# A change to a kernel

A Trainium2 kernel in raw Bass. Each change is traced through the code before it is run; then its result is given, and at the end why.

## The inputs

From the reference program:

~~~python
D_MODEL = 1024
BATCH = 1
SEQ = 512
DEPTH = 1
MEM_TOKENS = 256
D_FF = 2816
NORM_EPS = 1e-6
GDN_HEADS = 4
GDN_HEAD_DIM = 128
GDN_WIDTH = GDN_HEADS * GDN_HEAD_DIM
GDN_CONV = 4
GDN_CHUNK = 64
MOBA_HEADS = 4
MOBA_HEAD_DIM = 64
MOBA_WIDTH = MOBA_HEADS * MOBA_HEAD_DIM
MOBA_BLOCK = 256
MOBA_TOPK = 3
MOBA_Q_BLOCK = 128
MEM_HEADS = 4
MEM_HEAD_DIM = 64
MEM_WIDTH = MEM_HEADS * MEM_HEAD_DIM
D_MIX = GDN_WIDTH + MOBA_WIDTH + MEM_WIDTH
IN_SPLITS = (GDN_WIDTH, GDN_WIDTH, GDN_WIDTH, GDN_WIDTH, GDN_HEADS, GDN_HEADS,
             MOBA_WIDTH, MOBA_WIDTH, MOBA_WIDTH, MEM_WIDTH)
kernel_name = "hymba_gdn_moba_macaron_layer"
_drawn_inputs = setup_inputs
def setup_inputs(seed: int = 0) -> dict:
    key = jax.random.key(seed)
    ks = jax.random.split(key, 24)
    f32 = jnp.float32
    L = DEPTH
    d_in = sum(IN_SPLITS)
    def dense(k, fan_in, fan_out):
        return jax.random.normal(k, (L, fan_in, fan_out), f32) * fan_in ** -0.5
    def gain(k, n):
        return 1.0 + 0.02 * jax.random.normal(k, (L, n), f32)
    dt = jnp.exp(jax.random.uniform(ks[8], (L, GDN_HEADS), f32, math.log(1e-3), math.log(1e-1)))
    return {
        "x": jax.random.normal(ks[0], (BATCH, SEQ, D_MODEL), f32),
        "mem": jax.random.normal(ks[1], (BATCH, MEM_TOKENS, D_MODEL), f32),
        "ffn1_norm": gain(ks[2], D_MODEL),
        "ffn1_w_gate": dense(ks[3], D_MODEL, D_FF),
        "ffn1_w_up": dense(ks[4], D_MODEL, D_FF),
        "ffn1_w_down": dense(ks[5], D_FF, D_MODEL),
        "mix_norm": gain(ks[6], D_MODEL),
        "w_in": dense(ks[7], D_MODEL, d_in),
        "gdn_conv_w": jax.random.normal(ks[9], (L, GDN_CONV, 3 * GDN_WIDTH), f32) * GDN_CONV ** -0.5,
        "gdn_a_log": jnp.log(jax.random.uniform(ks[10], (L, GDN_HEADS), f32, 1.0, 16.0)),
        "gdn_dt_bias": dt + jnp.log(-jnp.expm1(-dt)),
        "gdn_out_norm": gain(ks[11], GDN_HEAD_DIM),
        "moba_q_norm": gain(ks[12], MOBA_HEAD_DIM),
        "moba_k_norm": gain(ks[13], MOBA_HEAD_DIM),
        "mem_norm": gain(ks[14], D_MODEL),
        "w_mem_kv": dense(ks[15], D_MODEL, 2 * MEM_WIDTH),
        "mem_q_norm": gain(ks[16], MEM_HEAD_DIM),
        "mem_k_norm": gain(ks[17], MEM_HEAD_DIM),
        "w_out": dense(ks[18], D_MIX, D_MODEL),
        "ffn2_norm": gain(ks[19], D_MODEL),
        "ffn2_w_gate": dense(ks[20], D_MODEL, D_FF),
        "ffn2_w_up": dense(ks[21], D_MODEL, D_FF),
        "ffn2_w_down": dense(ks[22], D_FF, D_MODEL),
    }
def setup_inputs(seed=0):
    import zlib
    import numpy as np
    out = dict(_drawn_inputs(seed))
    spreads = {}
    factors = {'ffn1_norm': 5.773,
     'mix_norm': 4.022,
     'gdn_out_norm': 20.352,
     'moba_q_norm': 196.241,
     'moba_k_norm': 144.86,
     'mem_norm': 32.981,
     'mem_q_norm': 27.458,
     'mem_k_norm': 33.616,
     'ffn2_norm': 34.517}
    for name, (base, spread) in spreads.items():
        noise = np.random.default_rng([zlib.crc32(name.encode()), seed]).standard_normal(out[name].shape)
        drawn = base * np.exp(spread * noise) if base else spread * noise
        out[name] = __import__('jax').numpy.asarray(drawn.astype(out[name].dtype))
    for name, factor in factors.items():
        out[name] = (out[name] * factor).astype(out[name].dtype)
    return out
~~~

## The kernel

This version passes the check below. Parts that the changes do not touch are left out, as marked.

~~~python
from contextlib import ExitStack
import concourse.bass as bass
from concourse import mybir
F32 = mybir.dt.float32
F32R = mybir.dt.float32r
ALU = mybir.AluOpType
ACT = mybir.ActivationFunctionType
AX = mybir.AxisListType
P = 128
T = 512
NC_ = T // P
D = 1024
KD = D // P
M = 256
MC = M // P
FG = 2816 // 256
H = 4
DH = 64
# ... lines 19 to 22 left out
U_FIRST, U_MEM = 0, 2
# ... lines 24 to 29 left out
U_SECOND = [4, U_FFN[1] + 2]
# ... lines 31 to 34 left out
HALF = T // 2
K2 = KD // 2
PIECE = 512
SLOTS = RING * 4
CLASSIC = 3
# ... lines 40 to 44 left out
LATE = (0, FAST - 1)
(T_B11, T_1, T_3, T_2, T_B21, T_B22, T_4) = range(7)
C_ID, C_UP, C_ONE, C_NEG, C_LEV = 0, P, 2 * P, 3 * P, 4 * P
# ... lines 48 to 54 stand in the diff
S_MQ, S_MK, S_CQ, S_CK = S_OG + 1, S_OG + 2, S_OG + 3, S_OG + 4
S_ALOG = S_OG + 5
S_DT = S_ALOG + H
S_N = S_DT + H
def build(nc, stream, fast_stream, x_in, mem_in, ab_in, small_in, const_in, out):
    with ExitStack() as ctx:
        arena_bytes = 208 * 1024
        arena = ctx.enter_context(nc.sbuf_tensor("arena", [P, (arena_bytes - 600) // 4], F32))
        base = (nc.sbuf_base - arena_bytes + 600 + 255) // 256 * 256
        cursor = [base]
        def place(name, shape, dt=F32, at=None):
            size = 4
            for n in shape[1:]:
                size *= n
            if at is None:
                at = cursor[0]
                cursor[0] += (size + 31) // 32 * 32
            return nc.alloc_sbuf_tensor_at(name, shape, dt, offset=at), at, at + (size + 31) // 32 * 32
        def operand(name, at):
            hi, _, low_at = place(f"{name}_hi", [P, K2, HALF], F32R, at=at)
            lo, _, _ = place(f"{name}_lo", [P, K2, HALF], F32R, at=low_at)
# ... lines 76 to 79 left out
        x, _, _ = place("x", [P, KD, T])
        ahi, a_hi0, _ = place("ahi", [P, KD, T], F32R)
        alo, a_lo0, _ = place("alo", [P, KD, T], F32R)
        raw, _, _ = place("raw", [P, RAW, 2048])
        whi, whi_at, _ = place("whi", [P, RING, 2048], F32R)
        wlo, wlo_at, _ = place("wlo", [P, RING, 2048], F32R)
        rbc, _, _ = place("rbc", [P, T])
        cst, _, _ = place("cst", [P, C_N])
        small, _, _ = place("small", [P, S_N])
        rtm, _, _ = place("rtm", [P, 3, NC_])
        rmem, _, _ = place("rmem", [P, 2, MC])
        msq_, _, _ = place("stat_mean", [P, 48])
        root, _, _ = place("stat_root", [P, 48])
        newt, _, _ = place("stat_newton", [P, 48])
        inv0, _, _ = place("stat_inv", [P, 48])
        rqk, _, _ = place("rqk", [P, 8, NC_])
        ratt, _, _ = place("ratt", [P, 6, NC_, 2])
# ... lines 97 to 102 stand in the diff
        rowinv, _, _ = place("rowinv", [P, 4])
        cursor[0] = (cursor[0] + 255) // 256 * 256
        mid = cursor[0]
        qkv, _, _ = place("qkv", [P, 12, T])
        z, z_at, _ = place("z", [P, H, T])
        mq, _, _ = place("mq", [P, 2, T])
        mk, _, _ = place("mk", [P, 2, T])
        cq, cq_at, _ = place("cq", [P, 2, T])
        mv, _, _ = place("mv", [P, NC_, M])
        ck, _, _ = place("ck", [P, 2, M])
        cv, _, _ = place("cv", [P, MC, M])
        kt, kt_at, _ = place("kt", [P, NC_, H, P])
        pt, pt_at, _ = place("pt", [P, NC_, H, P])
        xt, xt_at, _ = place("xt", [P, NC_, H, P])
        dec, dec_at, _ = place("dec", [P, H, P])
        at_, at_at, _ = place("at", [P, 2, H, P])
        abr, _, _ = place("abr", [P, MV], at=dec_at)
        abhi, _, nxt = place("abhi", [P, MV], F32R, at=at_at)
# ... lines 121 to 130 stand in the diff
        bm, xn = ([place(f"{n}{pair}", [P, 2, H, DH], at=(kt_at + two, whi_at + slot)[pair] + i * one)[0]
                   for pair in range(2)] for i, n in enumerate(("bm", "xn")))
        ty = [place(f"ty{pair}", [P, 2, T], at=(pt_at + two, whi_at + slot + two)[pair])[0] for pair in range(2)]
        mem_prob = [place(f"mem_prob{i}", [P, M], at=(spare if i < 2 else xt_at + two + one) + i % 2 * M * 4)[0]
                    for i in range(4)]
        mem_ptr, _, _ = place("mem_ptr", [P, 2, MC, P], at=xt_at + two)
        decs = [dec, dec, dec, place("dec3", [P, H, P], at=whi_at + slot + two)[0]]
        prob = [place(f"prob{i}", [P, T], at=a_hi0 + i * one)[0] for i in range(4)]
        ptr = [place(f"ptr{i}", [P, 2, NC_, P], at=wlo_at + slot + i * two)[0] for i in range(2)]
        rsb, _, nxt = place("rsb", [P, H, P], at=a_lo0)
        vsb, _, nxt = place("vsb", [P, H, P], at=nxt)
        state, _, _ = place("state", [P, 2, H, P], at=nxt)
        gbuf, _, nxt = place("gbuf", [P, 2, T], at=mid)
        hhi, _, nxt = place("hhi", [P, 4, T], F32R, at=nxt)
        hlo, _, nxt2 = place("hlo", [P, 4, T], F32R, at=nxt)
        sqx, _, _ = place("sqx", [P, KD, T], at=z_at)
        memx, _, nxt = place("memx", [P, KD, M], at=kt_at)
        memhi, _, nxt = place("memhi", [P, KD, M], F32R, at=nxt)
        memlo, _, nxt = place("memlo", [P, KD, M], F32R, at=nxt)
        memsq, _, _ = place("memsq", [P, KD, M], at=cq_at)
        warm, _, _ = place("warm", [P, T], F32R, at=mid)
        msum, _, _ = place("msum", [P, M], at=at_at + 3 * M * 4)
        p6_at = nxt2
        mksq, _, nxt2 = place("mksq", [P, 2, M], at=nxt2)
        ck_rows, _, _ = place("ck_rows", [P, MC, M], at=spare)
        assert nxt2 <= z_at
        ahi2, _, _ = place("ahi2", [P, KD, T], F32R, at=kt_at)
        alo2, _, _ = place("alo2", [P, KD, T], F32R, at=z_at)
        sqx2, _, nxt2 = place("sqx2", [P, KD, T], at=mid + 2 * T * 4)
        sum2_hi, sum2_lo, ones_r = (place(f"sum2_{i}", [P, T], F32R, at=nxt2 - (KD - i) * T * 4)[0] for i in (1, 2, 7))
        x_hi, x_lo, x_sq = (ahi, ahi, ahi2), (alo, alo, alo2), (sqx, sqx, sqx2)
        p6, _, nxt2 = place("p6", [P, 2, HALF], at=p6_at)
        u2, _, nxt2 = place("u2", [P, 2, HALF], at=nxt2)
# ... lines 164 to 173 left out
        psum = [ctx.enter_context(nc.psum_tensor(f"bank{i}", [P, T], F32)) for i in range(8)]
        ident, upper = cst[:, C_ID:C_ID + P], cst[:, C_UP:C_UP + P]
# ... lines 176 to 181 left out
        def heads(bank):
            return psum[bank][:, :].rearrange("p (h t) -> p h t", h=H)
# ... lines 184 to 220 left out
        def two(i):
# ... lines 222 to 230 left out
        def gcol(n, h, c):
            return gates[:, n, h * NC_ + c:h * NC_ + c + 1]
# ... lines 233 to 242 left out
        w_hi, w_lo, w_used = sem("w_hi"), sem("w_lo"), sem("w_used")
# ... lines 244 to 264 left out
        p_done, p_evac, conv_done, qkv_ready = sem("p_done"), sem("p_evac"), sem("conv_done"), sem("qkv_ready")
# ... lines 266 to 270 left out
        g_dve, g_act, g_pe = sem("g_dve"), sem("g_act"), sem("g_pe")
        gates_ready, rqk_ready, ratt_ready = sem("gates_ready"), sem("rqk_ready"), sem("ratt_ready")
# ... lines 273 to 276 left out
        mkbc_ps, mk_ready = sem("mkbc_ps"), sem("mk_ready")
        b_ready, bt_ps, y_ps, y_sb, xyx_ps, x_upd = (
            sem(n) for n in ("b_ready", "bt_ps", "y_ps", "y_sb", "xyx_ps", "x_upd"))
# ... lines 280 to 304 left out
        PREP_BANKS = [(4, 5, 6), (4, 5, 6), (0, 4, 6), (1, 5, 0)]
        CONV_BANKS, CK_BANK = (4, 5), 7
        T_BANK, Y_BANKS = 4, (5, 6)
        SCORE_BANKS, TURN_BANKS = (2, 3), (7, 0)
# ... lines 309 to 318 left out
        def _(sp):
            def part(u, c0, c1, done):
                sp.dma_start(raw[:, u % RAW, c0:c1], stream[u:u + 1, :, c0:c1].rearrange("o p n -> (o p) n")
                             ).then_inc(done, 16)
# ... lines 323 to 334 left out
            sp.dma_start(cst[:, 0:C_LEV], const_in[:, 0:C_LEV]).then_inc(cst_in, 16)
            sp.dma_start(cst[:, C_SEL:C_N], const_in[:, C_SEL:C_N]).then_inc(cst_in, 16)
# ... lines 337 to 340 left out
            sp.dma_start(cst[:, C_LEV:C_SEL], const_in[:, C_LEV:C_SEL]).then_inc(masks_in, 16)
# ... lines 342 to 382 left out
        def _(pool):
# ... lines 384 to 393 left out
            def piece_low(f, i, q):
                g = (0, 0, 0, 0, 1, 1, 1, 1, 0, 0, 0, 1, 1, 1)[q]
                src, at = (("raw", 3), ("sum", 0), ("sum", 1), ("sum", 2), ("raw", 3), ("sum", 0), ("sum", 1), ("sum", 2),
# ... lines 397 to 458 left out
        def _(act):
# ... lines 460 to 540 left out
            def pieces_high(f, i, q, n):
                pos = down_at(i) if q == 14 else piece_at(i, q)
                if i == FAST:
                    pos = LAST_DOWN
                    g, src, at = 2, "raw", 0
                    act.wait_ge(fast_in[2], 16 * ((FAST + 1) * f + FAST + 1))
                else:
                    g = 2 if q >= 14 else 0 if q in (0, 1, 2, 3, 8, 9, 10) else 1
                    src, at = {0: ("raw", 3), 1: ("sum", 0), 4: ("raw", 3), 5: ("sum", 0), 8: ("raw", 0), 10: ("sum", 3),
# ... lines 550 to 564 left out
                c0 = PIECE * at
# ... lines 566 to 685 left out
            def square(i):
                src = (cq, mq, mk)[i // 2][:, i % 2, :]
                act.wait_ge(p_evac, 16 + i + 1)
                if i >= 4:
                    act.wait_ge(sqa_used, i - 3)
                A.activation(sqa[:, i % 4, :], src, ACT.Square).then_inc(sqa_ready, 1)
# ... lines 692 to 694 left out
            def prep_decay(c):
                g = PREP_BANKS[c][0]
                act.wait_ge(dpre, c + 1)
                A.activation(decs[c][:], decs[c][:], ACT.Exp).then_inc(dexp, 1)
                A.activation(heads(g), heads(g), ACT.Exp).then_inc(eg_ready, 1)
            def prep_keys(c):
                act.wait_ge(prep_ps[3], c + 1)
                for h in range(H):
                    A.activation(kt[:, c, h, :], heads(PREP_BANKS[c][1])[:, h, :], ACT.Copy,
                                 scale=gcol(G_ET, h, c)).then_inc(kt_ready, 1)
            def prep_values(c):
                act.wait_ge(prep_ps[4], c + 1)
                for h in range(H):
                    A.activation(qkv[:, 8 + h, c * P:(c + 1) * P], heads(PREP_BANKS[c][2])[:, h, :],
                                 ACT.Copy, scale=gcol(G_IRK, h, c)).then_inc(bv_ready, 1)
# ... lines 710 to 750 left out
            def copy(p, e):
                n = p // 2 + 1
                act.wait_ge(pt_ps, n_turn(p) + e + 1)
                A.activation(ptr[p % 2][:, e, 0:n, :], heads(TURN_BANKS[e])[:, 0:n, :], ACT.Copy).then_inc(pt_sb, 1)
# ... lines 755 to 761 left out
            def scan_v(c):
# ... lines 763 to 765 left out
                A.activation(vsb[:], heads(SCAN_BANK), ACT.Copy).then_inc(v_sb, 1)
            def o_row_copy():
                act.wait_ge(o_rows, NC_ - 1)
                act.wait_ge(s_upd, 4 * (NC_ - 1))
                act.wait_ge(o_ps, NC_ - 1)
                A.activation(state[:, 0, 0:NC_ - 1, :], heads(STAT_BANK)[:, 0:NC_ - 1, :], ACT.Copy).then_inc(o_row_sb, 1)
            def silu_z(t):
                act.wait_ge(p_evac, 22 + t + 1)
                A.activation(z[:, t, :], z[:, t, :], ACT.Silu).then_inc(z_ready, 1)
            def scan_o(c):
                act.wait_ge(o_ps, c + 1)
                A.activation(qkv[:, 0:H, c * P:(c + 1) * P], heads(O_BANKS[c]), ACT.Copy).then_inc(o_sb, 1)
                A.activation(qkv[:, H:2 * H, c * P:(c + 1) * P], heads(O_BANKS[c]), ACT.Square).then_inc(o_sb, 1)
            sqrt(4, 32)
            weight_hi(U_IN + 8)
            act.wait_ge(g_dve, 1)
# ... lines 782 to 784 left out
            act.wait_ge(g_dve, 2)
# ... lines 786 to 793 left out
            act.wait_ge(g_dve, 4)
# ... lines 795 to 799 left out
            act.wait_ge(gates_ready, 1)
# ... lines 801 to 833 left out
            mem_weights(5, 1)
            level_copy(0, 5)
            mem_copy(4)
# ... lines 837 to 846 stand in the diff
            prep_keys(2)
            mem_copy(7)
            prep_keys(3)
# ... lines 850 to 921 left out
        def _(dve):
            V = nc.vector
            links = [0]
            def link(ins):
                links[0] += 1
                ins.then_inc(dve_chain, 1)
                dve.wait_ge(dve_chain, links[0])
            def mean(n, src, dst, scale):
                V.tensor_scalar(dst, src, scale, EPS, ALU.mult, ALU.add).then_inc(mean_ready, 1)
                dve.wait_ge(mean_ready, n + 1)
            def rsqrt(n, width, dst, done, c0=0):
# ... lines 933 to 938 left out
                V.scalar_tensor_tensor(out=dst, in0=t, scalar=1.5, in1=i0, op0=ALU.add,
                                       op1=ALU.mult).then_inc(done, 1)
            def x_low(stage, gain, d):
                dve.wait_ge(a_hi, KD * stage + d + 1)
                V.scalar_tensor_tensor(out=x_lo[stage][:, d, :], in0=x[:, d, :], scalar=col(gain + d),
                                       in1=x_hi[stage][:, d, :].bitcast(F32), op0=ALU.mult,
                                       op1=ALU.subtract).then_inc(a_lo, 1)
            def sum_tiles(sq, done):
                link(V.tensor_tensor(sq[:, 0:4, :], sq[:, 0:4, :], sq[:, 4:8, :], ALU.add))
                link(V.tensor_tensor(sq[:, 0:2, :], sq[:, 0:2, :], sq[:, 2:4, :], ALU.add))
                V.tensor_tensor(sq[:, 0, :], sq[:, 0, :], sq[:, 1, :], ALU.add).then_inc(done, 1)
# ... lines 950 to 968 left out
            def x_stat_wide(stage, n):
# ... lines 970 to 977 left out
                V.tensor_tensor(sum2_lo[:], wide, sum2_hi[:].bitcast(F32), ALU.subtract).then_inc(sum_ready, 1)
# ... lines 979 to 989 left out
            def part_lo(u, c0, c1, split, count, done):
                dve.wait_ge(split, count)
                V.tensor_tensor(wlo[:, u % RING, c0:c1], raw[:, u % RAW, c0:c1],
                                whi[:, u % RING, c0:c1].bitcast(F32), ALU.subtract).then_inc(done, 1)
            def mem_low(k0, k1):
                for k in range(k0, k1):
                    dve.wait_ge(mem_hi, k + 1)
                    V.scalar_tensor_tensor(out=memlo[:, k, :], in0=memx[:, k, :], scalar=col(S_GMEM + k),
                                           in1=memhi[:, k, :].bitcast(F32), op0=ALU.mult,
                                           op1=ALU.subtract).then_inc(mem_lo, 1)
# ... lines 1000 to 1034 left out
            def ck_scale():
                dve.wait_ge(ck_raw, MC)
                rows = ck_rows[:].rearrange("p c (h d) -> p (c h) d", h=H)
                V.tensor_tensor(rows, rows, rmk[:].rearrange("p c h -> p (c h)").unsqueeze(2).broadcast_to(
                    [P, MC * H, DH]), ALU.mult).then_inc(rmk_ready, 2)
# ... lines 1040 to 1063 left out
            def hidden_low(f, unit):
                n, b = 2 * FG * f + 2 * unit, 2 * (unit % 2)
                for a in range(2):
                    dve.wait_ge(h_hi, n + a + 1)
                    V.tensor_tensor(hlo[:, b + a, :], gbuf[:, a, :], hhi[:, b + a, :].bitcast(F32),
                                    ALU.subtract).then_inc(h_lo, 1)
# ... lines 1070 to 1074 left out
            def t_total(f, j):
# ... lines 1076 to 1081 left out
                elif j == T_2:
                    dve.wait_ge(w_used, U_SECOND[f] + 5)
# ... lines 1084 to 1088 left out
                V.tensor_tensor(t_source(f, j), a, b, ALU.subtract).then_inc(t_sum, 1)
            def t_low(f, j):
                dve.wait_ge(t_hi, 7 * f + j + 1)
                V.tensor_tensor(tt[f][j][1][:], t_source(f, j), tt[f][j][0][:].bitcast(F32),
                                ALU.subtract).then_inc(t_lo, 1)
# ... lines 1094 to 1112 left out
            def down_low(f, i):
                dve.wait_ge(f_hi, (BODY * FAST + 4) * f + down_at(i) + 4)
                c0 = 0
# ... lines 1116 to 1141 left out
            def fast_hidden_low(f, i):
                b = (i + CLASSIC) % 2
                for e in range(2):
                    dve.wait_ge(h_hi, 2 * FG * f + 2 * (i + CLASSIC) + e + 1)
                    V.tensor_tensor(quarters(hlo, b, e), two(e), quarters(hhi, b, e).bitcast(F32),
                                    ALU.subtract).then_inc(h_lo, 1)
# ... lines 1148 to 1151 left out
            def ffn(f):
                d0 = KD * FG * f
                gate_scale(f, 0)
                if f == 0:
                    dve.wait_ge(ab_hi, 1)
                    V.tensor_tensor(ablo[:], abr[:], abhi[:].bitcast(F32), ALU.subtract).then_inc(ab_lo, 1)
# ... lines 1158 to 1259 left out
            def evacuate(q, dst):
                dve.wait_ge(p_done, q + 1)
                V.tensor_tensor(dst, psum[in_bank(q)][:], rbc[:], ALU.mult).then_inc(p_evac, 1)
            def conv(q):
                o, i = psum[CONV_BANKS[q % 2]][:], cin[:, q % 2, :]
                dve.wait_ge(p_evac, q + 1)
# ... lines 1266 to 1290 left out
            def mv_evacuate(c):
# ... lines 1292 to 1297 left out
                V.tensor_scalar(gate_hc(G_B)[:, :, c], tile[:, M + H:MV], rtm[:, 1, c:c + 1], None,
                                ALU.mult).then_inc(p_evac, 1)
                links[0] += 2
# ... lines 1301 to 1306 stand in the diff
            rsqrt(4, 32, rqk[:].rearrange("p t c -> p (t c)"), rqk_ready)
            mv_evacuate(2)
            mv_evacuate(3)
            dve.wait_ge(p_evac, 16)
            dve.wait_ge(dve_chain, links[0])
            V.scalar_tensor_tensor(out=gate(G_NEG), in0=gate(G_A), scalar=-1.0, in1=gate(G_A), op0=ALU.mult,
                                   op1=ALU.min).then_inc(g_dve, 1)
# ... lines 1314 to 1318 left out
            V.reciprocal(gate(G_BETA), gate(G_EB)).then_inc(g_dve, 1)
            evacuate(16, cq[:, 0, :])
            dve.wait_ge(g_act, 4)
            link(V.scalar_tensor_tensor(out=gate(G_LN), in0=gate(G_A), scalar=0.0, in1=gate(G_LN), op0=ALU.max,
                                        op1=ALU.add))
            V.scalar_tensor_tensor(out=gate_hc(G_G), in0=gate_hc(G_LN), scalar=-1.0,
                                   in1=rowmax[:].unsqueeze(2).broadcast_to([P, H, NC_]), op0=ALU.mult,
# ... lines 1326 to 1333 stand in the diff
            link(V.tensor_tensor(gate(G_GK), gate(G_GK), gate(G_LB), ALU.add))
            rq = rqk[:, 0:H, :].rearrange("p h c -> p (h c)")
            rk = rqk[:, H:2 * H, :].rearrange("p h c -> p (h c)")
            link(V.tensor_tensor(gates[:, G_RKB, :], rk, gates[:, G_BETA, :], ALU.mult))
            link(V.tensor_scalar(gate(G_SR), gate(G_EG), -1.0, None, ALU.mult))
            link(V.tensor_tensor(gates[:, G_IRK, :], rk, msq_[:, 16:32], ALU.mult))
            link(V.tensor_tensor(gates[:, G_ET, :], rk, gates[:, G_ET, :], ALU.mult))
            link(V.tensor_tensor(gates[:, G_ET, :], gates[:, G_RKB, :], gates[:, G_ET, :], ALU.mult))
            V.tensor_scalar(rq, rq, float(P) ** -0.5, None, ALU.mult).then_inc(gates_ready, 1)
            def mem_norm():
                dve.wait_ge(sqa_used, 2)
                mean(5, psum[7][:, 32:48], msq_[:, 32:48], 1.0 / DH)
                rsqrt(5, 16, ratt[:, 4:6, :, :].rearrange("p t c e -> p (t c e)"), dve_chain, 32)
                links[0] += 1
                dve.wait_ge(dve_chain, links[0])
                r = ratt[:, 4:6, :, :].rearrange("p t c e -> p (t c e)")
# ... lines 1350 to 1366 stand in the diff
                dve.wait_ge(prep_ps[0], c + 1)
                if 1 <= c <= 2:
                    dve.wait_ge(at_ready, 2 * c)
                    dve.wait_ge(pt_ready, c)
                for h in range(H):
                    i = V.scalar_tensor_tensor(out=decs[c][:, h, :], in0=heads(PREP_BANKS[c][0])[:, h, :],
                                               scalar=gcol(G_GK, h, c), in1=negmask, op0=ALU.subtract, op1=ALU.add)
                i.then_inc(dpre, 1)
# ... lines 1375 to 1385 left out
            def prep_scores(c):
# ... lines 1387 to 1391 left out
                V.tensor_tensor(pt[:, c, :, :], heads(qb), decs[c][:], ALU.mult).then_inc(pt_ready, 1)
# ... lines 1393 to 1398 left out
            def level_zero(pair):
                dve.wait_ge(bt_ps, pair + 1)
                V.tensor_tensor(xn[pair][:].rearrange("p j h t -> p (j h) t"),
                                cst[:, C_IDC:C_IDC + DH].unsqueeze(1).broadcast_to([P, 2 * H, DH]),
                                psum[Y_BANKS[0]][:, :].rearrange("p (m t) -> p m t", m=2 * H),
                                ALU.subtract).then_inc(x_upd, 2)
            def level_update(pair, l):
                dve.wait_ge(xyx_ps, n_y(pair, l) + 1)
                if l < LAST:
                    dve.wait_ge(x_upd, n_x(pair, l))
                    for e in range(2):
                        x_e = xn[pair][:, :, e::2, :]
                        V.tensor_tensor(x_e, x_e, step(Y_BANKS[e]), ALU.subtract).then_inc(x_upd, 1)
# ... lines 1412 to 1440 left out
            def mem_scale(p, e):
                a = 2 * p + e
                scaled(a, mem_prob[a % 4][:, :])
# ... lines 1444 to 1450 left out
            def result_low(p):
                c, t = divmod(p, 2)
                dve.wait_ge(yb_hi, p + 1)
                V.tensor_tensor(alo[:, 4 + t, c * P:(c + 1) * P], psum[TURN_BANKS[0]][:, 0:P],
                                ahi[:, 4 + t, c * P:(c + 1) * P].bitcast(F32), ALU.subtract).then_inc(yb_lo, 1)
            def mem_low_part(t):
                dve.wait_ge(ym_hi, t + 1)
                V.tensor_tensor(alo[:, 6 + t, :], cq[:, t, :], ahi[:, 6 + t, :].bitcast(F32),
                                ALU.subtract).then_inc(ym_lo, 1)
# ... lines 1460 to 1467 left out
            def scan_s(c):
                dve.wait_ge(kv_ps, c + 1)
                if c == 0:
                    V.tensor_copy(state[:, 1, :, :], heads(SCAN_BANK)).then_inc(s_upd, 4)
# ... lines 1472 to 1512 left out
            mem_out(1)
            level_update(0, 3)
# ... lines 1515 to 1545 stand in the diff
            row_max(0, 1)
            prep(2)
            prep_scores(2)
            prep_query(2)
            level_update(0, 6)
            mem_scale(7, 0)
# ... lines 1552 to 1620 left out
            V.tensor_tensor(gates[:, 0:8, :], gates[:, G_GC:G_GC + 1, :].broadcast_to([P, 8, 16]),
                            rq.unsqueeze(1).broadcast_to([P, 8, 16]), ALU.mult).then_inc(ro_ready, 1)
# ... lines 1623 to 1625 left out
            for h in range(H):
# ... lines 1627 to 1631 left out
                if h >= 1:
                    dve.wait_ge(y_hi, h)
                    V.tensor_tensor(alo[:, h - 1, :], qkv[:, 7 + h, :], ahi[:, h - 1, :].bitcast(F32),
                                    ALU.subtract).then_inc(y_lo, 1)
            dve.wait_ge(y_hi, H)
            V.tensor_tensor(alo[:, H - 1, :], qkv[:, 11, :], ahi[:, H - 1, :].bitcast(F32),
                            ALU.subtract).then_inc(y_lo, 1)
# ... lines 1639 to 1649 left out
        def _(pe):
            E = nc.tensor
            def split_product(dst, w, act_, n, last, flip=False, used=0, count=None):
# ... lines 1653 to 1655 left out
                for i, (a, b) in enumerate(terms):
                    ins = E.matmul(dst, a, b, start=(n == 0 and i == 0), stop=(n == last and i == 2))
                    if used and i == 0:
                        ins.then_inc(w_used, int(used))
# ... lines 1660 to 1664 left out
            def x_stats(stage):
                pe.wait_ge(sum_ready, stage + 1)
                for c in range(NC_):
                    i = E.matmul(psum[STAT_BANKS[stage][0]][:, c:c + 1], x_sq[stage][:, 0, c * P:(c + 1) * P], ones[:, 0:1],
                                 start=True, stop=True)
                    if c == 0 and stage > 0:
                        i.then_inc(w_used, 1)
                i.then_inc(stat_done, 1)
            def x_sums(stage):
                pe.wait_ge(sum_ready, stage + 1)
                for e in range(2):
                    i = E.matmul(psum[STAT_BANKS[stage][0]][:], ones_r[:, 0:P],
                                 (sum2_hi, sum2_lo)[e][:], start=(e == 0),
                                 stop=(e == 1))
# ... lines 1679 to 1691 stand in the diff
                    i = spread(STAT_BANKS[stage][1], c * P, rtm[:, stage, c:c + 1].broadcast_to([P, P]))
                i.then_inc(rbc_ps, 1)
            def mem_keys_values():
# ... lines 1695 to 1721 left out
            def up_tile(u, a, bank, done, free=None, used=False, stage=0):
# ... lines 1723 to 1727 left out
                return i.then_inc(done, 1)
            def down(u, b, free):
                for d in range(KD):
                    if free + d - 3 > 0:
                        pe.wait_ge(x_added, free + d - 3)
                    for k in range(2):
                        i = split_product(psum[4 + d % 4][:], wparts(u, k, d * P, P, D),
                                          (hhi[:, 2 * b + k, :], hlo[:, 2 * b + k, :]), k, 1,
                                          used=d == 0 and k == 0)
# ... lines 1737 to 1749 left out
            def seventh(f, i, q, j, bank, h, start, fresh, done=None):
# ... lines 1751 to 1757 left out
                hi, lo, _ = tt[f][j]
# ... lines 1759 to 1766 left out
                if done is not None:
                    ins.then_inc(done, 1)
# ... lines 1769 to 1780 left out
            def first_pair(u, bank, done):
                for k in range(KD):
# ... lines 1783 to 1793 left out
                    for a in range(2):
                        i = split_product(psum[bank + a][:], wparts(u, k, a * P, P, 256),
                                          (ahi[:, k, :], alo[:, k, :]), k, KD - 1,
                                          used=u > U_FIRST and k == 0 and a == 0)
                        if k == KD - 1:
                            i.then_inc(done, 1)
            def ffn(f, stage):
# ... lines 1801 to 1810 left out
                else:
                    pe.wait_ge(w_lo, u0 + 1)
                    for k in range(KD):
                        pe.wait_ge(a_lo, KD * stage + k + 1)
                        i = split_product(psum[0][:], wparts(u0, k, 0, P, 256),
                                          (x_hi[stage][:, k, :], x_lo[stage][:, k, :]), k, KD - 1,
                                          used=k == 0)
# ... lines 1818 to 1820 left out
                    for k in range(KD):
                        if k == KD // 2:
                            x_sums(stage)
                        i = split_product(psum[2][:], wparts(u0 + 1, k, 0, P, 256),
                                          (x_hi[stage][:, k, :], x_lo[stage][:, k, :]), k, KD - 1,
                                          used=k == 0)
                    i.then_inc(up_done, 1)
                    up_tile(u0 + 1, 1, 3, up_done, stage=stage)
                for n in range(1, CLASSIC):
                    v, done = U_SECOND[f] + 3 * (n - 1), 2 * CLASSIC * f + 2 * n
# ... lines 1831 to 1866 left out
            def in_part(q, n, a, k0, k1):
                if k0 == 0 and n >= 6:
                    pe.wait_ge(w_lo, U_IN + n + 1)
                if k0 == 0 and q >= 4:
                    pe.wait_ge(p_evac, q - 3 if q < 12 else q - 1 if q < 24 else q)
                for k in range(k0, k1):
                    i = split_product(psum[in_bank(q)][:], wparts(U_IN + n, k, a * P, P, 256),
                                      (ahi[:, k, :], alo[:, k, :]), k, KD - 1, used=n >= 2 and a == 0 and k == 0)
                if k1 == KD:
                    i.then_inc(p_done, 1)
            def in_tile(q, n, a):
                in_part(q, n, a, 0, KD)
            def mv_part(c, k0, k1):
                q = 12 + c
                if k0 == 0:
                    pe.wait_ge(w_lo, U_IN + 7)
                    pe.wait_ge(ab_lo, 1)
                    pe.wait_ge(p_evac, q - 3 if c < 2 else q - 1)
# ... lines 1885 to 1943 left out
            def att_turn():
                pe.wait_ge(att_row_sb, 1)
                for c in range(NC_):
                    i = E.transpose(psum[7][:, c * P:(c + 1) * P], sqa[:, 2, c * P:(c + 1) * P], ident)
                i.then_inc(sqa_used, 1)
            def gate_sums():
# ... lines 1950 to 1970 stand in the diff
                kb = PREP_BANKS[c][1]
                if c == 1:
# ... lines 1973 to 1976 left out
                elif c == 3:
                    pe.wait_ge(x_upd, n_x(1, 0))
# ... lines 1979 to 1984 stand in the diff
                qb = PREP_BANKS[c][2]
                for h in range(H):
                    i = E.matmul(heads(qb)[:, h, :], qkv[:, 4 + h, cs], qkv[:, h, cs], start=True, stop=True)
# ... lines 1988 to 2011 left out
            def level_first(pair, l):
                pe.wait_ge(x_upd, n_x(pair, l))
                if l == 1:
                    pe.wait_ge(qe_ready, 2)
                    pe.wait_ge(kt_ready, 8 + 4 * pair)
                    pe.wait_ge(bv_ready, 8 + 4 * pair)
                x = xn[pair]
                if l < LAST:
                    pe.wait_ge(b_ready, n_b(pair, l) + 1)
                    for j in range(2):
                        for q in range(2):
                            for r in range(2):
                                for e in range(2):
                                    E.matmul(psum[Y_BANKS[r]][half[e], y_out(j, q)], bm[pair][half[r], j, 2 * q + e, :],
                                             x[half[r], j, 2 * q + e, :], start=True, stop=True)
                    for j in range(2):
                        for q in range(2):
                            i = E.transpose(psum[T_BANK][:, M * j + P * q:M * j + P * q + P],
                                            x[:, j, 2 * q:2 * q + 2, :].rearrange("p h t -> p (h t)"), ident)
                else:
                    for j in range(2):
                        for h in range(H):
                            E.matmul(pairs_of(Y_BANKS[0])[half[1], j, h, :], at_[half[0], j, h, half[1]],
                                     x[half[0], j, h, :], start=True, stop=True)
                    for j in range(2):
                        for h in range(H):
                            for r in half:
                                i = E.matmul(pairs_of(T_BANK)[r, j, h, :], x[r, j, h, :], ident[r, r],
                                             start=True, stop=True)
                i.then_inc(y_ps, 1)
# ... lines 2042 to 2058 left out
            def mem_scores(p):
                c, t = divmod(p, 2)
                cs = slice(c * P, (c + 1) * P)
                if p == 0:
                    pe.wait_ge(ck_ready, 1)
                    pe.wait_ge(cv_ready, MC)
                    pe.wait_ge(p_evac, 18)
# ... lines 2066 to 2082 left out
            def mem_out(p):
                c, t = divmod(p, 2)
                pe.wait_ge(pt_sb, p + 1)
                for b in range(MC):
                    for e in range(2):
                        v = DH * (2 * t + e)
                        i = E.matmul(psum[TURN_BANKS[0]][half[e], 0:P], cv[:, b, v:v + DH], mem_ptr[:, e, b, :],
                                     start=(b == 0), stop=(b == MC - 1))
                i.then_inc(pv_done, 1)
            def scores(p):
                c, t = divmod(p, 2)
# ... lines 2094 to 2100 stand in the diff
                    else:
                        pe.wait_ge(nm_ready, 2 * (NM + p) - 1 + e)
                    E.matmul(psum[SCORE_BANKS[e]][:, 0:w], mq[half[e], t, cs], mk[half[e], t, 0:w], start=True,
                             stop=True).then_inc(s_ps, 1)
            def turn(p, e):
# ... lines 2106 to 2116 left out
                for b in range(n):
                    bank, m = (TURN_BANKS[0], e * n + b) if p < 4 else (TURN_BANKS[e], b)
# ... lines 2119 to 2121 left out
            def values(p):
# ... lines 2123 to 2125 left out
                for b in range(n):
                    for e in range(2):
                        v = DH * (2 * t + e)
                        i = E.matmul(psum[TURN_BANKS[0]][half[e], 0:P], mv[:, b, v:v + DH], ptr[p % 2][:, e, b, :],
# ... lines 2130 to 2143 stand in the diff
                for h in range(H):
                    i = E.matmul(heads(SCAN_BANK)[:, h, :], qkv[:, 4 + h, cs], state[:, c % 2, h, :],
                                 start=True, stop=True)
# ... lines 2147 to 2180 left out
            def o_stats(c):
# ... lines 2182 to 2193 left out
                i.then_inc(o_rows if c < NC_ - 1 else o_stat, 1)
# ... lines 2195 to 2204 left out
            mv_part(2, 0, K2)
            mv_part(2, K2, KD)
            mv_part(3, 0, K2)
            mv_part(3, K2, KD)
            in_tile(16, 7, 0)
            in_part(17, 7, 1, 0, K2)
# ... lines 2211 to 2217 stand in the diff
            in_part(19, 8, 1, K2, KD)
            prep_decay(0)
            prep(0)
            in_part(20, 9, 0, 0, K2)
            in_part(20, 9, 0, K2, KD)
# ... lines 2223 to 2257 left out
            level_first(0, 3)
            in_part(24, 11, 0, 4, 6)
            level_second(0, 3)
# ... lines 2261 to 2286 stand in the diff
            mem_out(5)
            level_second(0, 6)
            mem_turn(6)
# ... lines 2290 to 2363 left out
            def out_terms(d, ks, used=0):
                for k in ks:
                    terms = split_product(psum[4 + d % 4][:], wparts(U_OUT + d // 2, k, (d % 2) * P, P, 256),
                                          (ahi[:, k, :], alo[:, k, :]), order.index(k), KD - 1,
                                          used=used if k == order[0] else 0)
# ... lines 2369 to 2375 left out
            E.transpose(psum[0][:, 0:P], gates[:, 0:8, :].rearrange("p n m -> p (n m)"), ident).then_inc(ro_turned, 1)
            out_terms(2, order[:2])
            pe.wait_ge(ro_rows, 1)
            for c in range(NC_):
                for h in range(H):
                    rows = slice(32 * h, 32 * h + 32)
# ... lines 2382 to 2394 left out
            for d in range(4, KD):
# ... lines 2396 to 2398 left out
                out_terms(d, order, used={4: 2, 6: 1}.get(d, 0)).then_inc(wo_ps, 1)
            ffn(1, 2)
def constants():
# ... lines 2402 to 2410 left out
    for l in range(LEVELS - 1):
        s = 1 << l
        same = (row[:, None] // (2 * s)) == (m[None, :] // (2 * s))
        c[:, C_LEV + l * DH:C_LEV + (l + 1) * DH] = same & (row[:, None] % (2 * s) < s) & (m[None, :] % (2 * s) >= s)
    c[:, C_IDC:C_IDC + DH] = row[:, None] == m[None, :]
    rel = np.arange(T)[None, :] - (T - P) - i[:, None]
# ... lines 2417 to 2422 stand in the diff
def kernel(**inputs):
    import numpy as np
    import concourse.bacc as bacc
    from concourse.bass_utils import run_bass_kernel_spmd
    a = {k: np.ascontiguousarray(v) for k, v in inputs.items()}
# ... lines 2428 to 2434 left out
    def fast_units(g, u, d):
        def blocks(w, i):
# ... lines 2437 to 2481 left out
~~~

## The check

Each version is built for the chip and then run in the instruction-level simulator with its race detector on. The run must end, and the outputs must be finite and agree with the reference within bounds. A version can fail by a data race, a semaphore race, a deadlock, NaN or inf, wrong values, a read of memory that it has not written, or a refusal by the build. The simulator fills memory that was never written with NaN and refuses most reads of bytes that still belong to an earlier tile. The race detector takes semaphore waits and drains, with what follows from them, as order. Queue order serves between TensorE's matmuls and transposes, except in the row-tile case below; on another engine it does not order a compute instruction's write after an earlier compute instruction's read, whatever the distance. It also counts as data races, when nothing orders them, two engines on one PSUM bank and 32-partition quadrant, reads included; two matmuls from different row tiles of one tiling mode into one bank and quadrant; and two Pool instructions in which different Q7 cores both read or both write the same 16 partitions, the cores being counted from each operand's start partition. A wait on an engine's compute instruction covers its earlier compute instructions. Most reads of SBUF or PSUM bytes last written under another tensor's name are refused, padding included.

## Change 1, to the kernel above

~~~diff
--- before.py
+++ after.py
@@ -48,7 +48,9 @@
 C_IDC = C_LEV + (LEVELS - 1) * DH
 C_REL = C_IDC + DH
 C_SEL = C_REL + T
-C_N = C_SEL + 2
+C_BLK = C_SEL + 2
+C_PICK = C_BLK + 8
+C_N = C_PICK + 8
 S_G1, S_GM, S_G2, S_GMEM = 0, KD, 2 * KD, 3 * KD
 S_CONV = 4 * KD
 S_OG = S_CONV + 12 * 4
@@ -97,6 +99,8 @@
         rmk, _, _ = place("rmk", [P, MC, H])
         gain_qk, _, _ = place("gain_qk", [P, 2])
         gates, _, _ = place("gates", [P, 16, 16])
+        picks, _, _ = place("picks", [P, 4], F32R)
+        columns_of = [place(f"columns{i}", [P, 2, 16], F32R)[0] for i in range(2)]
         rowmax, _, _ = place("rowmax", [P, 4])
         negmax, _, _ = place("negmax", [P, 4])
         rowsum, _, _ = place("rowsum", [P, 4])
@@ -121,10 +125,12 @@
         ablo, _, _ = place("ablo", [P, MV], F32R, at=nxt)
         _, spare, _ = place("spare", [P, T])
         top = cursor[0]
-        print("SLACK", base + arena_bytes - 600 - top, "nxt2", z_at - nxt2 if 0 else "", "z_at",z_at, "mid", mid)
+        assert top <= base + arena_bytes - 600, (top, base + arena_bytes)
         cin, _, nxt = place("cin", [P, 2, T + 4], at=kt_at)
         sqk, _, _ = place("sqk", [P, 4, T], at=xt_at)
         sqa, _, _ = place("sqa", [P, 4, T], at=z_at)
+        blocks = [place(f"blocks{i}", [32, H, P], F32R, at=xt_at + i * T * 4)[0] for i in range(2)]
+        pairs_pick = place("pairs_pick", [32, 4, DH], F32R, at=z_at + 3 * T * 4)[0]
         one = T * 4
         two = 2 * one
         slot = (U_OUT - 1) % RING * 2048 * 4
@@ -837,10 +843,10 @@
             mem_weights(6, 0)
             mem_weights(6, 1)
             level_copy(0, 6)
+            prep_decay(2)
             mem_weights(7, 0)
             mem_weights(7, 1)
             mem_copy(5)
-            prep_decay(2)
             prep_decay(3)
             weights(0, 0)
             mem_copy(6)
@@ -1301,6 +1307,20 @@
             dve.wait_ge(qk_turned, 2)
             dve.wait_ge(qk_read, 1)
             mean(4, turned_sums, token_sums(msq_[:, 16:32]), 1.0)
+            def column_parts(i, src, values):
+                hi, lo = columns_of[i][:, 0, :], columns_of[i][:, 1, :]
+                link(V.tensor_copy(hi, src))
+                return V.tensor_tensor(lo, values, hi.bitcast(F32), ALU.subtract)
+            def spread_blocks(i, turned_rows):
+                return V.tensor_tensor(blocks[i][:], turned_rows.unsqueeze(1).broadcast_to([32, H, P]),
+                                       cst[0:32, C_BLK + 4 * i:C_BLK + 4 * i + 4].unsqueeze(2).broadcast_to([32, H, P]),
+                                       ALU.mult)
+            def decay_blocks():
+                dve.wait_ge(g_pe, 2)
+                spread_blocks(0, psum[6][0:32, P:2 * P]).then_inc(g_dve, 1)
+            def mk_blocks():
+                dve.wait_ge(mkbc_ps, 1)
+                spread_blocks(1, psum[0][0:32, 0:P]).then_inc(mk_ready, 1)
             mv_evacuate(0)
             mv_evacuate(1)
             dve.wait_ge(conv_done, 12)
@@ -1326,8 +1346,11 @@
                                    op1=ALU.mult).then_inc(g_dve, 1)
             dve.wait_ge(g_pe, 1)
             link(V.tensor_copy(gates[:, G_GC:G_GC + 2, :], psum[6][:, 64:96].rearrange("p (n m) -> p n m", n=2)))
+            V.tensor_copy(picks[:], cst[:, C_PICK:C_PICK + 4])
+            column_parts(0, psum[6][:, 64:80], psum[6][:, 64:80])
             V.tensor_tensor(gate(G_GT), gate(G_GL), gate(G_GC), ALU.subtract).then_inc(g_dve, 1)
             evacuate(17, cq[:, 1, :])
+            decay_blocks()
             dve.wait_ge(g_act, 7)
             link(V.scalar_tensor_tensor(out=gate(G_GK), in0=gate(G_GK), scalar=-2.0, in1=gate(G_GC), op0=ALU.mult,
                                         op1=ALU.add))
@@ -1350,17 +1373,20 @@
                 V.tensor_scalar(r, r, SCALE, None, ALU.mult).then_inc(ratt_ready, 1)
             def qk_norm():
                 dve.wait_ge(sqa_used, 3)
+                V.tensor_copy(pairs_pick[:], cst[0:32, C_PICK + 4:C_PICK + 8].unsqueeze(2).broadcast_to([32, 4, DH]))
                 mean(6, psum[7][:].rearrange("p (c j t) -> p j c t", c=NC_, j=4)[:, :, :, 0:2],
                      msq_[:, 0:32].rearrange("p (j c e) -> p j c e", j=4, c=NC_), 1.0 / DH)
             def qk_norm_end():
                 rsqrt(6, 32, ratt[:, 0:4, :, :].rearrange("p t c e -> p (t c e)"), dve_chain)
                 links[0] += 1
                 dve.wait_ge(dve_chain, links[0])
+                rk = ratt[:, 2:4, :, :].rearrange("p t c e -> p (t c e)")
+                column_parts(1, rk, rk)
                 for h in range(H):
                     r = ratt[:, h // 2, :, h % 2]
                     V.tensor_scalar(r, r, SCALE / SLOPES[h], None, ALU.mult).then_inc(ratt_ready, 1)
             def mk_scale(t):
-                dve.wait_ge(mkbc_ps, t + 1)
+                dve.wait_ge(mkbc_ps, t + 2)
                 V.scalar_tensor_tensor(out=mk[:, t, :], in0=psum[0][:], scalar=gain_qk[:, 0:1],
                                        in1=mk[:, t, :], op0=ALU.mult, op1=ALU.mult).then_inc(mk_ready, 1)
             def prep_decay(c):
@@ -1515,31 +1541,32 @@
             V.memset(xt[half[1], 0:2, :, half[0]], 0.0).then_inc(corner_zero, 1)
             qk_norm_end()
             evacuate(24, z[:, 2, :])
-            mk_scale(0)
+            mk_blocks()
             mem_scale(3, 0)
             mem_scale(3, 1)
             mem_out(2)
             mem_max(4, 1)
+            mk_scale(0)
             level_update(0, 4)
             mem_max(5, 0)
             mem_out(3)
             mem_max(5, 1)
+            mk_scale(1)
             mem_scale(4, 0)
             mem_scale(4, 1)
             mem_max(6, 0)
             mem_max(6, 1)
-            evacuate(25, z[:, 3, :])
+            mem_scale(5, 0)
+            mem_scale(5, 1)
             level_update(0, 5)
             mem_out(4)
-            mem_scale(5, 0)
-            mem_scale(5, 1)
             mem_scale(6, 0)
-            mk_scale(1)
+            evacuate(25, z[:, 3, :])
+            prep_decay(2)
             mem_max(7, 0)
             mem_max(7, 1)
             link(V.tensor_tensor(inv0[:, 0:16], rq, rq, ALU.mult))
             mem_scale(6, 1)
-            prep_decay(2)
             prep_decay(3)
             row_max(0, 0)
             mem_out(5)
@@ -1679,13 +1706,6 @@
                 i.then_inc(stat_done, 1)
             def spread(bank, c0, column):
                 return E.matmul(psum[bank][:, c0:c0 + P], column, ident, start=True, stop=True)
-            def spread_pair(bank, c0, two, used=False):
-                for e in range(2):
-                    i = E.matmul(psum[bank][e * DH:(e + 1) * DH, c0:c0 + P], two[:, e:e + 1].broadcast_to([P, DH]),
-                                 ident, start=True, stop=True)
-                    if used and e == 0:
-                        i.then_inc(w_used, 1)
-                return i
             def x_spread(stage):
                 pe.wait_ge(rtm_ready, stage + 1)
                 for c in range(NC_):
@@ -1950,21 +1970,27 @@
                 pe.wait_ge(g_dve, 3)
                 E.matmul(psum[6][:, 64:80], upper, gates[:, G_G, :], start=True, stop=True)
                 E.matmul(psum[6][:, 80:96], ones, gates[:, G_G, :], start=True, stop=True).then_inc(g_pe, 1)
+            def turn_columns(i, out, done):
+                E.transpose(out, columns_of[i][:].bitcast(F32).rearrange("p n m -> p (n m)"), ident).then_inc(done, 1)
+            def decay_turn():
+                pe.wait_ge(g_dve, 4)
+                turn_columns(0, psum[6][0:32, P:2 * P], g_pe)
+            def mk_turn():
+                pe.wait_ge(ratt_ready, 2)
+                pe.wait_ge(p_evac, 23)
+                turn_columns(1, psum[0][0:32, 0:P], mkbc_ps)
             def prep_decay(c):
                 if c == 0:
-                    pe.wait_ge(gates_ready, 1)
+                    pe.wait_ge(g_dve, 5)
                     pe.wait_ge(qkv_ready, 12)
                 elif c == 1:
                     pe.wait_ge(qe_ready, 1)
                 elif c == 2:
-                    pe.wait_ge(mk_ready, 2)
+                    pe.wait_ge(mk_ready, 3)
                 else:
                     pe.wait_ge(p_evac, 26)
-                for h in range(H):
-                    i = E.matmul(heads(PREP_BANKS[c][0])[:, h, :], gcol(G_G, h, c).broadcast_to([P, P]), upper,
-                                 start=True, stop=True)
-                    if c == 2 and h == 0:
-                        i.then_inc(w_used, 1)
+                i = E.matmul(psum[PREP_BANKS[c][0]][:], picks[0:32, c:c + 1].broadcast_to([32, P]),
+                             blocks[0][:].rearrange("p h t -> p (h t)"), start=True, stop=True)
                 i.then_inc(prep_ps[0], 1)
             def prep(c):
                 cs = slice(c * P, (c + 1) * P)
@@ -1979,6 +2005,8 @@
                     pe.wait_ge(qe_ready, 3)
                 for h in range(H):
                     i = E.matmul(heads(kb)[:, h, :], qkv[:, 4 + h, cs], qkv[:, 4 + h, cs], start=True, stop=True)
+                    if c == 2 and h == 0:
+                        i.then_inc(w_used, 1)
                 i.then_inc(prep_ps[1], 1)
             def prep_scores(c):
                 cs = slice(c * P, (c + 1) * P)
@@ -2094,7 +2122,7 @@
                 cs = slice(c * P, (c + 1) * P)
                 w = P * (c + 1)
                 if p == 0:
-                    pe.wait_ge(mk_ready, 2)
+                    pe.wait_ge(mk_ready, 3)
                 for e in range(2):
                     if p == 0:
                         pe.wait_ge(exp_done, 2 * NM - 1 + e)
@@ -2130,14 +2158,9 @@
                                      start=(b == 0), stop=(b == n - 1))
                 i.then_inc(pv_done, 1)
             def mk_spread(t):
-                if t == 0:
-                    pe.wait_ge(ratt_ready, 1 + H)
-                    pe.wait_ge(p_evac, 23)
-                else:
-                    pe.wait_ge(mk_ready, 1)
-                for c in range(NC_):
-                    i = spread_pair(0, c * P, ratt[:, 2 + t, c, :])
-                i.then_inc(mkbc_ps, 1)
+                pe.wait_ge(mk_ready, t + 1)
+                E.matmul(psum[0][:], pairs_pick[:, 2 * t:2 * t + 2, :].rearrange("p e n -> p (e n)"),
+                         blocks[1][:].rearrange("p h t -> p (h t)"), start=True, stop=True).then_inc(mkbc_ps, 1)
             def scan_k(c):
                 cs = slice(c * P, (c + 1) * P)
                 pe.wait_ge(s_upd, 4 * c)
@@ -2211,7 +2234,9 @@
             att_stats(0)
             in_part(17, 7, 1, K2, KD)
             gate_sums()
-            in_tile(18, 8, 0)
+            in_part(18, 8, 0, 0, K2)
+            decay_turn()
+            in_part(18, 8, 0, K2, KD)
             att_stats(1)
             in_part(19, 8, 1, 0, K2)
             mem_scores(0)
@@ -2261,26 +2286,27 @@
             in_part(24, 11, 0, 6, 8)
             mem_turn(2)
             level_first(0, 4)
-            mk_spread(0)
+            mk_turn()
             mem_out(2)
             in_part(25, 11, 1, 0, 2)
+            mk_spread(0)
             in_part(25, 11, 1, 2, 4)
             mem_turn(3)
-            in_part(25, 11, 1, 4, 6)
             level_second(0, 4)
             mem_out(3)
             mem_scores(5)
+            mk_spread(1)
             level_first(0, 5)
-            in_part(25, 11, 1, 6, 8)
+            in_part(25, 11, 1, 4, 6)
             mem_turn(4)
             mem_scores(6)
             level_second(0, 5)
             mem_out(4)
-            mk_spread(1)
+            in_part(25, 11, 1, 6, 8)
+            prep_decay(2)
+            level_first(0, 6)
             mem_scores(7)
-            level_first(0, 6)
             mem_turn(5)
-            prep_decay(2)
             prep_decay(3)
             prep(2)
             scores(0)
@@ -2417,6 +2443,12 @@
     c[:, C_REL:C_REL + T] = np.where(rel <= 0, rel, -1e30)
     c[:, C_SEL] = i < DH
     c[:, C_SEL + 1] = i >= DH
+    r = (i % 16)[:, None]
+    n = np.arange(4)[None, :]
+    c[:, C_BLK:C_BLK + 4] = r // NC_ == n
+    c[:, C_BLK + 4:C_BLK + 8] = r % 8 // 2 == n
+    c[:, C_PICK:C_PICK + 4] = r % NC_ == n
+    c[:, C_PICK + 4:C_PICK + 8] = (r // 8 == n // 2) & (r % 2 == n % 2)
     return c
 def columns(w, start, n):
     return w[:, start:start + n].reshape(KD, P, n).transpose(1, 0, 2).reshape(P, KD * n)
~~~

### Trace

1. The hunks, in order.
 - Constants: `C_BLK` and `C_PICK` add 16 columns to `cst`, so `C_N` grows by 16.
 - New tiles: `picks` [P,4] and two `columns` [P,2,16], all F32R.
 - The print becomes an assert. `blocks0/1` [32,H,P] go at `xt_at` and `xt_at+2048`; `pairs_pick` [32,4,DH] goes at `z_at+6144`.
 - ACT: `prep_decay(2)` moves up behind `level_copy(0, 6)`.
 - DVE: helpers, new copies before `G_GT`, `decay_blocks` (g_dve, g_pe), `pairs_pick`, `column_parts(1)`, `mk_scale` wait `t + 2`, and a reordered schedule.
 - PE: `spread_pair` goes. `decay_turn` (bank 6), `mk_turn` (bank 0) and a one-matmul `prep_decay` and `mk_spread` arrive. The `w_used` increment moves to `prep(2)`. Waits on `mk_ready` become 3, and the order changes.
 - `constants()` fills the new masks.

2. Space. Before `mid`, the fixed tiles are x, ahi, alo = 49152 and rbc = 2048. `cst`, with six level masks, has 1490 columns = 5960, padded to 5984. The other small tiles are small 384, rtm 64, rmem 32, four stats 768, rqk 128, ratt 192, rmk 32, gain_qk 32, gates 1024, picks 32, columns 256, and four row tiles 128. These small tiles with `cst` sum to 9056. The sizes of `RING` and `RAW` are left out. If they take eight 8192-byte slots together (65536), the part is 125792, rounded to 125952. After `mid` the tiles sum to 86016, so top is 211968 against 212392. That leaves 424 bytes, above the at most 255 lost by rounding the base. The growth is 352 bytes before rounding. No overflow follows from the printed lines.

3. Decay values. `columns_of[0]` row index after the turn is n*16 + h*4 + c. `C_BLK` keeps `r // NC_ == h`, and `C_PICK` keeps `r % NC_ == c`. For c = 0, h = 1 only rows 4 and 20 survive, which are hi and lo of one cumulative sum. The old matmul gave the sum over tokens of G times `upper`; bank 6 columns 64:80 hold exactly that product. Hi is rounded by the F32R write and lo carries the remainder, so the value agrees closely.

4. Key norm values. `rk` is `ratt[:, 2:4]` with index t*8 + c*2 + e. `C_BLK+4` keeps `r % 8 // 2 == c`, and `C_PICK+4` keeps t = `r // 8`, e = `r % 2`, n = 2t+e. `pairs_pick[:, 2*t:2*t+2, :]` gives 128 stationary columns e*64+d. For t = 1, e = 0, c = 3 the rows are 14 and 30. The layout matches the removed `spread_pair`.

5. `g_dve` and `g_pe`. PE waits 3 before `gate_sums`, so `G_GT` brings 4 and `decay_blocks` brings 5. `decay_turn` waits 4; hi and lo precede `G_GT` on DVE, and a wait covers earlier instructions. The turn raises `g_pe` to 2, on which `decay_blocks` waits. `prep_decay(0)` waits 5. DVE's last bank 6 read at columns 64:96 is before 4, and its read at 128:256 is before 5, so neither meets a PE write to that bank. Only one input of each of these DVE instructions is PSUM, as the PSUM page demands.

6. Does dropping `gates_ready` from PE expose a scalar? DVE reads `G_GK` after its own link. ACT reads `G_ET` and `G_IRK` in `prep_keys` and `prep_values`, and has its own `act.wait_ge(gates_ready, 1)` ahead of them. Banks 4 and 5 are freed by `qkv_ready` 12.

7. `mk_ready` and `mkbc_ps`. Turn: mkbc 1. `mk_blocks`: ready 1. Spread 0 waits 1, giving mkbc 2; scale 0 waits 2, giving ready 2. Spread 1 waits 2, giving mkbc 3; scale 1 gives ready 3. Scores and `prep_decay(2)` wait 3. Each bank 0 access by one engine follows the other's. `mk_turn` waits `ratt_ready` 2: `mem_norm` gives 1 and head 0 gives 2, after both column parts. Heads scale only `ratt[:, 0:2]`, so `rk` stays intact.

8. Order for deadlock. DVE `mk_scale(0)` needs PE `mk_spread(0)`, whose predecessor `in_part(25, ..., 0, 2)` needs `p_evac` 25 from `evacuate(24)`, already past. `mk_scale(1)` needs `mk_spread(1)` behind `mem_scores(5)`; DVE `mem_max(5, ...)` needs the same scores. `mem_turn(4)` needs `mem_scale(4, 1)`, which follows `mk_scale(1)`, and PE reaches it later. `mem_scale(5, 1)` needs `mem_weights(5, 1)`, which ACT issues before `level_copy(0, 5)`. `evacuate(25)` needs `in_part(25, ..., 6, 8)`, and PE issues that before `prep_decay(2)`. `prep_decay(3)` then finds `p_evac` 26. ACT's `level_copy(0, 6)` needs `level_first(0, 6)`, behind PE `prep_decay(2)`, which waits for nothing later. No cycle closes.

9. `w_used`. One increment leaves `prep_decay(2)` and one enters `prep(2)`. Between them stands only `prep_decay(3)`, which increments nothing on it, so counts are kept. The removed helper's optional increment was not asked for in the printed calls.

10. `pairs_pick` shares bytes with `sqa` slot 3 and `z[:, 3]`. It is written after `sqa_used` 3. Its last read is `mk_spread(1)`; `evacuate(25)` overwrites after `p_done` 26, which PE reaches later. Closed.

11. `blocks` over `sqk` and `xt`. DVE has waited `qk_turned` 2, so the squares are spent. `mem_ptr` begins at +4096 and `mem_prob` at +6144, clear of both blocks. The memset of `xt` touches partitions 64 to 127 only. `blocks1` is last read by `mk_spread(1)`, before level 6.

12. `blocks0` is last read by `prep_decay(3)`, issued after `level_first(0, 6)`. Can `xt` chunk 0, partitions 0 to 31, be written before it? `level_first` at the last level puts the transposed diagonals in bank 4 and raises `y_ps`. ACT `level_copy(0, 6)` may copy them, and nothing printed makes it wait for `prep_decay(3)`. If its destination were `xt[half[0], ...]`, this would be a race. If it is a `ty` tile and `xt` is filled by `level_update(0, 6)`, the write follows `xyx_ps` from `level_second(0, 6)`, which is behind `prep_decay(3)` on PE. The body of `level_copy` is left out, so the question stays open.

13. Masks. `cst[:, C_SEL:C_N]` is in the second `cst_in` DMA, so the new columns are loaded; the wait on it is left out. K = 32 operands start at partition 0 on both sides, and 512 fp32 columns fill one bank.

14. Weighing: counts, values, bank order and the schedule all close. The riskiest access is the read of `blocks0` by `prep_decay(3)` while level 6 of pair 0 is in progress. The printed `level_second(0, 6)` closes it for `level_update`, while the ACT copy's destination is unseen. A race there would be the first fault if there is one. The printed lines establish none, so the forecast is a pass with real doubt.

Verdict before the run: it passes the check (chance of passing: 60 in 100).

### Result

The version failed with a data race.

~~~text
RaceCondition: Single-core race (core 0)
READ(blocks0_96) without proper synchronization with prior op WRITE(xt_86) which is Activation instruction #322, but this READ is only synchronized with Activation instructions through #319.
Prior Instruction I-1658 : ACT Activation out=[dt.float32@xt_86_set:[[2048, 64], [128, 8], [1, 64]]] in=[dt.float32@bank4_set:[[512, 64], [1, 512]], 0, 1, 0] func=ActivationFunctionType.Copy  update:S[y_sb]++1
Current Instruction I-8242 :  PE Matmult wait:S[p_evac]>=26 out=[dt.float32@bank1_set:[[512, 128], [1, 512]]] in=[dt.float32r@blocks0_96_set:[[512, 32], [1, 512]], dt.float32r@picks_69_set+3:[[4, 32], [0, 128]]] start_tensor_calc=True stop_tensor_calc=True tile_size=(32, 128) tile_position=(0, 0)  update:S[prep_ps0]++1
~~~

## Trying a fix

Step 12 left exactly this case open. ACT's I-1658 is `level_copy(0, 6)`, writing `xt` on 64 partitions; PE's I-8242 is `prep_decay(3)`, reading `blocks0` into bank 1. The read must precede the `y_ps` increment of `level_first(0, 6)`.

~~~diff
--- before.py
+++ after.py
@@ -2305,8 +2305,8 @@
             in_part(25, 11, 1, 6, 8)
             prep_decay(2)
+            prep_decay(3)
             level_first(0, 6)
             mem_scores(7)
             mem_turn(5)
-            prep_decay(3)
             prep(2)
             scores(0)
~~~

ACT's wait for `level_first(0, 6)` now covers both last reads of `blocks0`. The `prep_ps[0]` order and every count stay. The new risk is a cycle at `p_evac` 26: `evacuate(25)` follows `mem_scale(6, 0)`, whose scores precede on PE and whose weights precede `level_copy(0, 6)` on ACT, so none appears. Bank 1 likely has no other user between `evacuate(25)` and `prep_decay(3)`. Left-out bodies and a later hidden fault remain the doubt. Chance of passing: 85 in 100.

The patched version passed the check.

The pass bears out that the read of `blocks0` was not ordered against the copy, and that placing it before `level_first(0, 6)` orders it. The try's "must precede the `y_ps` increment" is too strict: any wait that puts the read before the copy serves. That the message's copy is `level_copy(0, 6)` is a reading of a left-out body. The patch cures the fault, on no chip run, and keeps the whole change. It adds an order: `level_first(0, 6)`, `mem_scores(7)` and `mem_turn(5)` now stand behind `p_evac` 26. An ACT wait for `prep_ps[0]` 4 before `level_copy(0, 6)` is another place, not tried here.

## Why change 1 failed

The rule is the check's own: of two engines' accesses to the same bytes, one a write, one must be ordered before the other by a wait. `blocks0` was placed at `xt_at`, so it is `xt` chunk 0 on partitions 0 to 31. Before the change, `prep_decay` read `gates` and `upper`, never `xt`, so its place behind `level_first(0, 6)` did no harm.

A chip could be harmed: the architecture page calls unsynced access to the same memory a real hazard, and the copy can replace blocks that chunk 3's decay still needs. Not run there.

The trace in hindsight. Step 12 reached the place and named the right pair: "If its destination were `xt[half[0], ...]`, this would be a race." It left that open, and step 14 still said that "the schedule all close" and chose a pass.

The printed code leaned the other way. `V.memset(xt[half[1], 0:2, :, half[0]], 0.0)` clears one corner of `xt` for the first pair, so the other quarters are filled piecewise. The last branch of `level_first` turns exactly the diagonal quarters, `x[r, j, h, :]`, into `pairs_of(T_BANK)`. Their likely home is the diagonal of `xt`, partitions 0 to 63 included. Step 12 set beside this the case that they went to a `ty` tile, and did not weigh the two by where the final transposed diagonals must end up.

The byte sum in step 2 recounts correctly (211968 against 212392) under its stated guess of eight slots, as do the semaphore counts in steps 5 and 7. Step 9's "only `prep_decay(3)`" holds for the old order alone: in the new one `level_first(0, 6)`, `mem_scores(7)` and `mem_turn(5)` also stand between `prep_decay(2)` and `prep(2)`. The total on `w_used` is unchanged, and in the patched version the same four calls stand there.

To carry over. When a change parks a new tile on bytes of a tile filled in pieces, find the first later write of any quarter that shares bytes with the new tile and require a wait that puts the new tile's last read before that write; here the last read stood behind `level_first(0, 6)`, whose `y_ps` releases the copy.
